# A change to a kernel

A Trainium2 kernel in raw Bass. Each change is traced through the code before it is run; then its result is given, and at the end why.

## The inputs

From the reference program:

~~~python
D_MODEL = 2048
BATCH = 1
SEQ = 256
DEPTH = 2
N_EVEN = (DEPTH + 1) // 2
N_ODD = DEPTH // 2
N_MEM = 256
RMS_EPS = 1e-6
D_FF = 4 * D_MODEL
DN_HEADS = 8
DN_HEAD_DIM = 128
DN_WIDTH = DN_HEADS * DN_HEAD_DIM
DN_CONV = 3
DN_CHUNK = 64
SC_WIDTH = D_MODEL - DN_WIDTH
SC_CONV = 3
EV_IN = 4 * DN_WIDTH + 4 * DN_HEADS + 3 * SC_WIDTH
EV_OUT = DN_WIDTH + SC_WIDTH
DSA_PATTERNS = ((128, 1), (512, 4), (2048, 16))
DSA_GROUPS = len(DSA_PATTERNS)
DSA_HEADS_PER_GROUP = 4
DSA_HEAD_DIM = 128
DSA_HEADS = DSA_GROUPS * DSA_HEADS_PER_GROUP
DSA_QKV = DSA_HEADS * DSA_HEAD_DIM
DSA_OUT = DSA_HEADS_PER_GROUP * DSA_HEAD_DIM
REL_BUCKETS = 32
REL_MAX_DIST = 1024
NEG_INF = -1e30
RW_HEADS = 8
RW_HEAD_DIM = 64
RW_WIDTH = RW_HEADS * RW_HEAD_DIM
RW_DECAY_LORA = 64
RW_AAA_LORA = 64
RW_GATE_LORA = 128
RW_SPLITS = (RW_WIDTH, RW_WIDTH, RW_WIDTH, RW_DECAY_LORA, RW_DECAY_LORA, RW_AAA_LORA, RW_AAA_LORA, RW_GATE_LORA)
RW_IN = sum(RW_SPLITS)
RW_GN_EPS = 64e-5
XA_HEADS = 4
~~~

The reference program's inputs, by name, type and shape:

~~~text
x: float32 [1, 256, 2048]
mem: float32 [1, 256, 2048]
rel_bias: float32 [32, 12]
norm_mix: float32 [2, 2048]
norm_xattn: float32 [2, 2048]
norm_mem: float32 [2, 2048]
norm_ffn: float32 [2, 2048]
xa_wq: float32 [2, 2048, 512]
xa_wk: float32 [2, 2048, 512]
xa_wv: float32 [2, 2048, 512]
xa_wo: float32 [2, 512, 2048]
xa_qn: float32 [2, 128]
xa_kn: float32 [2, 128]
ffn_w1: float32 [2, 2048, 8192]
ffn_w2: float32 [2, 8192, 2048]
ev_w_in: float32 [1, 2048, 7200]
ev_w_out: float32 [1, 2048, 2048]
dn_conv: float32 [1, 3072, 3]
dn_a_log: float32 [1, 2, 8]
dn_dt_bias: float32 [1, 2, 8]
dn_norm: float32 [1, 128]
sc_conv: float32 [1, 1024, 3]
od_w_in: float32 [1, 2048, 6528]
od_w_out: float32 [1, 1024, 2048]
ca_qn: float32 [1, 128]
ca_kn: float32 [1, 128]
rw_mu: float32 [1, 1920]
rw_w0: float32 [1, 2, 512]
rw_w2: float32 [1, 2, 64, 512]
rw_a0: float32 [1, 2, 512]
rw_a2: float32 [1, 2, 64, 512]
rw_g2: float32 [1, 128, 512]
rw_k_k: float32 [1, 512]
rw_k_a: float32 [1, 512]
rw_r_k: float32 [1, 8, 64]
rw_ln_w: float32 [1, 512]
rw_ln_b: float32 [1, 512]
~~~

## The kernel

This version passes the check below. Parts that the changes do not touch are left out, as marked.

~~~python
from contextlib import ExitStack
import concourse.bass as bass
from concourse import mybir
P = 128
D = 2048
S = 256
NT = S // P
KD = D // P
RAW = 4
SPLIT = 4
AHEAD = SPLIT
UNIT = 1024
# ... lines 13 to 21 left out
MULT, ADD, SUB, MAX = ALU.mult, ALU.add, ALU.subtract, ALU.max
# ... lines 23 to 34 left out
RW_W = RW_H * RW_N
RW_F = RW_W // P
# ... lines 37 to 40 left out
LEVELS = 7
# ... lines 42 to 52 left out
    at, chunk, unit = {}, 0, 0
    for name, chunks, units in GEMMS:
        at[name] = (chunk, unit)
# ... lines 56 to 71 left out
    at, n = {}, 0
    for name, width in table:
        at[name] = slice(n, n + width)
# ... lines 75 to 78 left out
        self.engine, self.sem, self.n = engine, sem, 0
# ... lines 80 to 83 left out
def build(nc, x_in, mem_in, stream, small, wide, masks, bias_table, rel_bias, bias_line, bias_rows, x_out):
# ... lines 85 to 89 left out
    with ctx:
        def sem(name):
            return ctx.enter_context(nc.semaphore(name))
        at = [1152]
# ... lines 94 to 124 left out
        aux = bank[4:]
# ... lines 126 to 135 left out
        def W(at, *shape):
            return view(work, at, *shape)
        def H(at, *shape):
            return view(hwork, at, *shape)
        def R(at, *shape):
            return view(rwork, at, *shape)
        def four(ap):
            return ap[:, :].rearrange("p (m n) -> p m n", n=P)
        def const_of(name, i, width=P):
            return const[:, C[name].start + i * width:C[name].start + (i + 1) * width]
        ident = const[:, C["ident"]]
# ... lines 147 to 166 left out
        s_xo, s_xoh, s_xoT = sem("s_xo"), sem("s_xoh"), sem("s_xoT")
        s_uh, s_u = sem("s_uh"), sem("s_u")
        s_ysp, s_abw = sem("s_ysp"), sem("s_abw")
        s_gqk = sem("s_gqk")
# ... lines 171 to 176 stand in the diff
        s_dss, s_cum, s_cumv, s_dms, s_dsd, s_dE, s_stats = (
            sem(n) for n in ("s_dss", "s_cum", "s_cumv", "s_dms", "s_dsd", "s_dE", "s_stats"))
        s_pre, s_diff, s_D, s_eg, s_AT, s_qtg, s_vb = (
            sem(n) for n in ("s_pre", "s_diff", "s_D", "s_eg", "s_AT", "s_qtg", "s_vb"))
# ... lines 181 to 192 left out
        s_wide, s_rw, s_rtanh, s_rwm, s_rlw0, s_lw, s_rgm, s_rgs, s_ram, s_ra, s_rvt, s_rv = (
            sem(n) for n in ("s_wide", "s_rw", "s_rtanh", "s_rwm", "s_rlw0", "s_lw", "s_rgm", "s_rgs", "s_ram", "s_ra", "s_rvt", "s_rv"))
# ... lines 195 to 202 left out
        NORM_NO = {name: i for i, name in enumerate(NORMS)}
# ... lines 204 to 224 left out
        def pe_keep_busy(out, n):
            for _ in range(n):
                nc.tensor.matmul(out[:, 0:256], lhsT=ident, rhs=const[:, 0:256], start=True, stop=True)
        def write_hi(act, u, turn=0):
# ... lines 229 to 233 left out
            nc.scalar.activation(split_hi[:, u % SPLIT], raw[:, b % RAW, (u % 2) * UNIT:(u % 2 + 1) * UNIT],
                                 ACT.Copy).then_inc(s_hi, 1)
        def write_lo(dve, u, turn=0):
            b = u // 2
            dve.wait_ge(s_hi, turn * FF_UNITS + (u + 1))
            nc.vector.tensor_tensor(split_lo[:, u % SPLIT], raw[:, b % RAW, (u % 2) * UNIT:(u % 2 + 1) * UNIT],
                                    f32(split_hi[:, u % SPLIT]), SUB).then_inc(s_lo, 1)
# ... lines 241 to 309 left out
        def _(sp):
# ... lines 311 to 318 left out
            sp.dma_start(bias_rows.rearrange("h p n -> p h n"),
                         bias_line.unsqueeze(0).broadcast_to([P, DSA_H, 512])).then_inc(s_bias_out, 16)
# ... lines 321 to 329 left out
        def pe_norm(pe, name, before=()):
            n, e = NORM_NO[name], SCALED.index(name) + 1
            pe.wait_ge(s_xn, e)
            for sem_, value in before:
# ... lines 334 to 434 left out
        def take_row_chunk(act, name, c, dst):
# ... lines 436 to 438 left out
            for t in range(NT):
                nc.scalar.activation(dst(t), banks[t][:, :], ACT.Copy).then_inc(taken, 1)
        def act_memory_root(act, l):
            act.wait_ge(s_mk_ms, l + 1)
            _, mk_ms, mk_sd, _ = mk_st[l]
            nc.scalar.activation(mk_sd, mk_ms, ACT.Sqrt).then_inc(s_mk_sd, 1)
        def act_memory_keys(act, l):
            for b in range(2):
                act.wait_ge(s_mk_tr, 2 * l + b + 1)
                nc.scalar.activation(mem_kT[l][:, 2 * b:2 * b + 2, :], aux[2 + b][:, :].rearrange("p (h s) -> p h s", s=S),
                                     ACT.Copy).then_inc(s_mkT, 1)
        def dve_memory_squares(dve, l):
            mk_ss, mk_ms, _, _ = mk_st[l]
# ... lines 452 to 458 left out
        def dve_memory_keys(dve, l):
            _, _, mk_sd, mk_r = mk_st[l]
# ... lines 461 to 545 left out
        def pt_out(b):
            t, hp = b // 2, b % 2
            dst = xpT[:, :, 2 * hp:2 * hp + 2, t * P:(t + 1) * P].rearrange("p m i s -> p i m s")
            return dst, aux[b][:, :].rearrange("p (i m s) -> p i m s", i=2, s=P)
        def act_out_cross(act, l, out_name):
# ... lines 551 to 611 left out
            for t in range(NT):
                nc.scalar.activation(mem_v[l][:, t, :], banks[t][:, :], ACT.Copy, scale=mm_rs[:, t:t + 1]).then_inc(taken, 1)
            for n, b in enumerate(XB):
# ... lines 615 to 617 left out
                dst, src = pt_out(b)
# ... lines 619 to 621 left out
            for b in range(2):
                act.wait_ge(s_xo, 2 * l + b + 1)
                nc.scalar.activation(oT_hi[:, 2 * b:2 * b + 2, :], aux[b][:, :].rearrange("p (h s) -> p h s", s=S),
                                     ACT.Copy).then_inc(s_xoh, 1)
# ... lines 626 to 634 left out
        def dve_out_cross(dve, l, out_name):
# ... lines 636 to 688 left out
            for n, b in enumerate(XB):
# ... lines 690 to 692 left out
                dst, src = pt_out(b)
                nc.vector.tensor_copy(dst, src).then_inc(s_xpt_d, 1)
            for b in range(2):
                dve.wait_ge(s_xoh, 2 * l + b + 1)
                nc.vector.tensor_tensor(oT_lo[:, 2 * b:2 * b + 2, :], aux[b][:, :].rearrange("p (h s) -> p h s", s=S),
                                        f32(oT_hi[:, 2 * b:2 * b + 2, :]), SUB).then_inc(s_xoT, 1)
# ... lines 699 to 734 left out
        def act_ffn(act, l):
            name = f"ffn{l}"
            hi_upto(act, starts[name][1] + AHEAD)
            def one_turn(turn, last):
                for c in range(FF_CHUNKS):
                    split_in_turn(write_hi, act, l, c, turn, last)
                    if c >= 4:
                        continue
# ... lines 743 to 758 left out
        def dve_ffn(dve, l):
            name = f"ffn{l}"
            lo_upto(dve, starts[name][1] + AHEAD)
            def one_turn(turn, last):
                for c in range(FF_CHUNKS):
                    split_in_turn(write_lo, dve, l, c, turn, last)
                    if c < 4:
                        dve.wait_ge(s_uh, turn * 4 + (4 * FF_TURNS * l + c + 1))
                        nc.vector.tensor_tensor(u_lo[:, 4 * c:4 * c + 4, :].rearrange("p k s -> p (k s)"), usq[:, c],
                                                f32(u_hi[:, 4 * c:4 * c + 4, :].rearrange("p k s -> p (k s)")), SUB).then_inc(s_u, 1)
                        continue
                    banks, taken = chunk_banks(name, c)
                    dve.wait_ge(s_used, turn * FF_UNITS + chunk_done(name, c))
                    for t in range(NT):
                        cols = x[:, t, (c - 4) * 512:(c - 3) * 512]
                        nc.vector.scalar_tensor_tensor(out=cols, in0=banks[t][:, :], scalar=linv[:, t:t + 1], in1=cols,
# ... lines 775 to 781 stand in the diff
                return ap.rearrange("p m (n two s) -> p m n two s", two=2, s=size)[:, :, :, int(right)]
            return ap.rearrange("p (n two s) -> p n two s", two=2, s=size)[:, :, int(right)]
        def level_mask(d, level):
            i = C["level"].start + (d * LEVELS + level) * P
            return const[:, i:i + P].unsqueeze(1).broadcast_to([P, 4, P])
        def nth(group, level, d, first=0, count=LEVELS):
            return (group * count + level - first) * 2 + d + 1
        def iv_p_of(group, level, d):
# ... lines 790 to 867 stand in the diff
        yscT = W(10240, 8, S)
        G = 12288
        stage = [W(G + 1032 * i, 4, S + 2) for i in range(2)]
        conv = [W(G + 2064 + 1024 * i, 4, S) for i in range(2)]
        cgate = W(G + 4112, 4, S)
        abT = W(17408, S)[0:32]
        dn_vT = W(6144, DN_H, S)
        q_sq, k_sq = H(0, DN_H, S), H(2048, NT, DN_H, P)
        dn_AT = [R(2048, 2, 4, P), W(G, 2, 4, P)]
        dn_Tt = [R(1024, 2, 4, P), W(G + 2048, 2, 4, P)]
        QKT = [R(0, 2, 4, P), H(0, 2, 4, P)]
# ... lines 879 to 886 stand in the diff
        def stat(at, n=32):
            return st[:, 128 + at:128 + at + n].rearrange("p (t n) -> p t n", t=NT)
        abv, beta, xb, ax, soft, decay_g = stat(0, 64), stat(64), stat(96), stat(128), stat(160), stat(192)
# ... lines 890 to 902 left out
        def pe_even(pe):
# ... lines 904 to 906 left out
            for k in range(KD):
                cols = slice(32 * k, 32 * k + 32)
# ... lines 909 to 915 left out
            for t in range(NT):
                m = nc.tensor.transpose(aux[1][:, 32 * t:32 * t + 32], abT[:, t * P:(t + 1) * P], ident[0:32, 0:32])
# ... lines 918 to 927 left out
            for b in range(8):
                for t in range(NT):
                    for i in range(2):
                        src = (dn_kT, dn_vT)[b // 4][:, 2 * (b % 4) + i, t * P:(t + 1) * P]
                        m = nc.tensor.transpose(bank[b][:, (2 * t + i) * P:(2 * t + i + 1) * P], src, ident)
# ... lines 933 to 935 left out
            for t in range(NT):
                for kind, masks_ in enumerate(((1, 3), (2, 0))):
# ... lines 938 to 954 left out
            for hp in range(DN_GROUPS):
                def between(slot):
                    if hp and slot < 5:
# ... lines 958 to 964 stand in the diff
                if u not in (2, 3):
                    return
                pe.wait_ge(s_y, u - 1)
                for b in range(2 * u - 4, 2 * u - 2):
                    for i in range(2):
                        for t in range(NT):
                            m = nc.tensor.transpose(aux[b][:, (2 * i + t) * P:(2 * i + t + 1) * P],
                                                    y_tok[:, t, 2 * b + i, :], ident)
# ... lines 973 to 980 left out
        def pe_delta_pre(pe, hp, d):
# ... lines 982 to 987 left out
            for i in range(2):
                for t in range(NT):
                    h, cols = 2 * hp + i, slice((2 * i + t) * P, (2 * i + t + 1) * P)
                    tile = slice(t * P, (t + 1) * P)
                    g_col = decay_g[:, t, 8 * d + h:8 * d + h + 1].broadcast_to([P, P])
                    b_col = brk[:, t, 8 * d + h:8 * d + h + 1].broadcast_to([P, P])
                    products = [(b[0], g_col, const_of("causal", 2 * d + 1)), (b[1], b_col, ident)]
# ... lines 995 to 1000 left out
        def pe_delta_tail(pe, hp, step):
            Tt = dn_Tt[hp % 2]
            at = lambda d, i: slice((2 * d + i) * P, (2 * d + i + 1) * P)
            both = [(d, i) for d in range(2) for i in range(2)]
            if step == 0:
                nxt = min(hp + 1, DN_GROUPS - 1)
                pe.wait_ge(s_AT, 2 * nxt + 2)
# ... lines 1008 to 1013 stand in the diff
                m.then_inc(s_vn1, 1)
            elif step == 1:
                pe.wait_ge(s_vn1s, hp + 1)
# ... lines 1017 to 1026 left out
            elif step == 3:
                pe.wait_ge(s_R, hp + 1)
                for d, i in both:
                    m = nc.tensor.matmul(bank[3][:, at(d, i)], lhsT=Tt[:, d, 2 * i + 1 - FIRST[d]], rhs=vb2[:, d, i],
# ... lines 1031 to 1044 left out
        def act_even(act):
            nc.scalar.activation(ab_hi[:, :], par[:, Q["ab_w"]], ACT.Copy).then_inc(s_abw, 1)
# ... lines 1047 to 1053 left out
            def silu(c):
                act.wait_ge(s_cv, c + 1)
                dst = (dn_qT, dn_kT, dn_vT)[c // 2][:, 4 * (c % 2):4 * (c % 2) + 4, :]
                nc.scalar.activation(dst, conv[c % 2], ACT.Silu).then_inc(s_silu, 1)
            for c in range(6):
# ... lines 1059 to 1065 left out
                for b in range(2):
                    nc.scalar.activation(stage[c % 2][:, 2 * b:2 * b + 2, 1:S + 1],
                                         banks[b][:, :].rearrange("p (h s) -> p h s", s=S), ACT.Copy).then_inc(taken, 1)
# ... lines 1069 to 1077 left out
            for half in range(2):
# ... lines 1079 to 1084 left out
                for b in range(2):
                    nc.scalar.activation(cgate[:, 2 * b:2 * b + 2, :], banks[b][:, :].rearrange("p (h s) -> p h s", s=S),
                                         ACT.Copy).then_inc(taken, 1)
# ... lines 1088 to 1091 left out
            for b in range(4):
                act.wait_ge(s_kvt, b + 1)
                dst = dn_k.rearrange("p t (h e) -> p t h e", e=P)[:, :, 2 * b:2 * b + 2, :]
                nc.scalar.activation(dst, bank[b][:, :].rearrange("p (t h e) -> p t h e", t=NT, e=P),
                                     ACT.Copy).then_inc(s_kv_a, 1)
# ... lines 1097 to 1102 left out
            for hp in range(DN_GROUPS):
                def between(level):
# ... lines 1105 to 1114 left out
            for b in range(4):
                nc.scalar.activation(hT_hi[:, 8 + 2 * b:10 + 2 * b, :], yscT[:, 2 * b:2 * b + 2, :], ACT.Copy).then_inc(s_ysp, 1)
# ... lines 1117 to 1120 left out
            for b in range(4):
                act.wait_ge(s_yt, b + 1)
                nc.scalar.activation(hT_hi[:, 2 * b:2 * b + 2, :], aux[b][:, :].rearrange("p (h s) -> p h s", s=S),
                                     ACT.Copy).then_inc(s_ysp, 1)
# ... lines 1125 to 1132 left out
        def act_delta_tail(act, hp, steps):
            for step in steps:
                ready, src, dst, done = ((s_vn1, 0, vn1, s_vn1s), (s_S, 1, S1, s_Ss), (s_vn2, 3, vn2, s_vn2s))[step]
                act.wait_ge(ready, hp + 1)
                nc.scalar.activation(dst.rearrange("p d i e -> p (d i) e"), four(bank[src]), ACT.Copy).then_inc(done, 1)
# ... lines 1138 to 1152 left out
        def dve_even(dve):
# ... lines 1154 to 1158 left out
            nc.vector.tensor_tensor(ab_lo[:, :], par[:, Q["ab_w"]], f32(ab_hi[:, :]), SUB).then_inc(s_abw, 1)
# ... lines 1160 to 1171 left out
            for c in range(6):
                _, taken = chunk_banks("ev_qkv", c)
# ... lines 1174 to 1212 left out
            for b in range(4):
                dst = dn_v.rearrange("p t (h e) -> p t h e", e=P)[:, :, 2 * b:2 * b + 2, :]
                nc.vector.tensor_copy(dst, bank[4 + b][:, :].rearrange("p (t h e) -> p t h e", t=NT, e=P)).then_inc(s_kv_d, 1)
# ... lines 1216 to 1237 left out
            for hp in range(DN_GROUPS):
                def between(level):
# ... lines 1240 to 1251 left out
            for b in range(4):
                dve.wait_ge(s_ysp, b + 1)
                nc.vector.tensor_tensor(hT_lo[:, 8 + 2 * b:10 + 2 * b, :], yscT[:, 2 * b:2 * b + 2, :],
                                        f32(hT_hi[:, 8 + 2 * b:10 + 2 * b, :]), SUB).then_inc(s_yT, 1)
# ... lines 1256 to 1268 left out
            for b in range(4):
                dve.wait_ge(s_ysp, b + 5)
                nc.vector.tensor_tensor(hT_lo[:, 2 * b:2 * b + 2, :], aux[b][:, :].rearrange("p (h s) -> p h s", s=S),
                                        f32(hT_hi[:, 2 * b:2 * b + 2, :]), SUB).then_inc(s_yT, 1)
# ... lines 1273 to 1275 left out
        def dve_delta_diff(dve, hp, d):
            b = pre_banks(hp, d)
            dve.wait_ge(s_pre, 2 * hp + d + 1)
            for m, t, j, _ in each_of(hp, d):
                i_ = nc.vector.scalar_tensor_tensor(out=Dm[:, d, m], in0=b[0][:, m * P:(m + 1) * P],
                                                    scalar=cum[:, t, j:j + 1], in1=const_of("neg", d), op0=SUB, op1=ADD)
            i_.then_inc(s_diff, 1)
        def dve_delta_masks(dve, hp, d):
            b = pre_banks(hp, d)
            dve.wait_ge(s_D, 2 * hp + d + 1)
            dve_step(nc.vector.tensor_tensor(DB[:, d], Dm[:, d], four(b[1]), MULT))
            for m, t, _, kh in each_of(hp, d):
                nc.vector.scalar_tensor_tensor(out=QKT[hp % 2][:, d, m], in0=bank[3][:, m * P:(m + 1) * P],
                                               scalar=dn_rn[:, t, kh:kh + 1], in1=Dm[:, d, m], op0=MULT, op1=MULT)
            for m, t, _, kh in each_of(hp, d):
                i_ = nc.vector.scalar_tensor_tensor(out=dn_AT[hp % 2][:, d, m], in0=bank[2][:, m * P:(m + 1) * P],
# ... lines 1292 to 1303 left out
        def dve_delta_out(dve, hp):
# ... lines 1305 to 1311 left out
            own = slice(2 * hp, 2 * hp + 2)
            dve_step(nc.vector.tensor_tensor(o_sq, o_tok[:, :, own, :], o_tok[:, :, own, :], MULT))
            dve_step(nc.vector.reduce_sum(o_ss.rearrange("p (t h) -> p t h", t=NT)[:, :, own], o_sq, AX_X))
        def pool_delta_values(pool, hp):
            if hp:
                pool.wait_ge(s_o, hp)
            for d in range(2):
                t1, t2 = FIRST[d], 1 - FIRST[d]
                for dst, src, t, w in ((vb1, dn_v, t1, beta), (vb2, dn_v, t2, beta), (kd1, dn_k, t1, kds)):
                    v = src[:, t, 2 * hp * P:(2 * hp + 2) * P].rearrange("p (i e) -> p i e", e=P)
                    m = nc.gpsimd.tensor_tensor(dst[:, d], v, lanes(per_dir(w, t, d, hp), P), MULT)
            m.then_inc(s_vb, 1)
        def pool_delta_pre(pool, hp, d):
            t2 = 1 - FIRST[d]
            pool.wait_ge(s_AT, 2 * hp + d + 1)
            AT = dn_AT[hp % 2]
            for level in range(2):
                pool_inv_mask(pool, hp, [AT[:, 0], AT[:, 1]], dn_inv[hp % 2], level, d)
            pool.wait_ge(s_eg, 2 * hp + d + 1)
            nc.gpsimd.tensor_tensor(qTg[hp % 2][:, d], dn_qT[:, 2 * hp:2 * hp + 2, t2 * P:(t2 + 1) * P], eg[:, d],
# ... lines 1332 to 1342 stand in the diff
                        pool_delta_values(pool, hp)
                if hp + 1 < DN_GROUPS:
                    for d in range(2):
                        pool_delta_pre(pool, hp + 1, d)
# ... lines 1347 to 1360 left out
        def act_bias(act):
            act.dma_start(rel[0:N_BUCKETS], rel_bias).then_inc(s_bt_in, 16)
            act.dma_start(btab, bias_table.rearrange("b (g n) -> b g n", g=DSA_G)).then_inc(s_bt_in, 16)
            for g in range(DSA_G):
                act.wait_ge(s_bias_m, g + 1)
                nc.scalar.activation(brow[:, g, :], aux[g][0:DSA_HG, :], ACT.Copy).then_inc(s_bias_s, 1)
# ... lines 1367 to 1374 left out
        bias, oPT = H(0, NT, DSA_H, S), H(6144, 2, 6, P)
# ... lines 1376 to 1464 left out
        def act_window(act):
            act.wait_ge(s_gqk, 2)
            for c in range(3):
# ... lines 1468 to 1472 left out
                for b in range(2):
                    v = banks[b][:, :].rearrange("p (h s) -> p h s", s=S)
                    nc.scalar.activation(oq_sq[:, c % 2, 2 * b:2 * b + 2, :], v, ACT.Square)
                    nc.scalar.activation(oq[:, 4 * c + 2 * b:4 * c + 2 * b + 2, :], v, ACT.Copy, scale=gca).then_inc(taken, 1)
# ... lines 1477 to 1485 left out
            for c in range(4):
# ... lines 1487 to 1491 left out
                for b in range(2):
                    n = 1 if (c, b) == (3, 1) else 2
                    nc.scalar.activation(rstage[c % 2][:, 2 * b:2 * b + n, 1:S + 1],
                                         banks[b][:, 0:n * S].rearrange("p (h s) -> p h s", s=S), ACT.Copy).then_inc(taken, 1)
# ... lines 1496 to 1502 left out
            for b in range(0, 6, 2):
                act.wait_ge(s_okt, b + 1)
                nc.scalar.activation(okT[:, 2 * b:2 * b + 2, :], aux[b % 4][:, :].rearrange("p (h s) -> p h s", s=S),
                                     ACT.Copy).then_inc(s_okT_a, 1)
# ... lines 1507 to 1514 left out
            for n, (hg, t) in enumerate(ITEMS):
# ... lines 1516 to 1521 left out
                nc.scalar.activation(oPT[:, p, 4:6, :], aux[2 * p + 1][:, 0:256].rearrange("p (m s) -> p m s", s=P),
                                     ACT.Copy).then_inc(s_optT, 1)
# ... lines 1524 to 1526 left out
                nc.scalar.activation(ycT[:, hg, t * P:(t + 1) * P], bank[p][:, 0:P], ACT.Copy).then_inc(s_oyc, 1)
        def dve_window(dve):
# ... lines 1529 to 1587 left out
            for n, (hg, t) in enumerate(ITEMS):
# ... lines 1589 to 1595 left out
                if n >= len(ITEMS) - RW_F:
                    f = n - (len(ITEMS) - RW_F)
# ... lines 1598 to 1605 left out
        rT, krT, vrT, wagT = W(9216, RW_F, S), W(10240, RW_F, S), W(11264, RW_F, S), W(12288, 3, S)
        rstage = [W(13056 + 1032 * i, 4, S + 2) for i in range(2)]
        ln_wb = W(17664, 2, RW_W)
        kk0T, ksqT, kmsT, krsT = (R(1024 * i, RW_F, S) for i in range(4))
        kkT, rv, lw, gout = W(0, RW_F, S), W(1024, NT, RW_W), W(2048, NT, 2, RW_W), W(4096, NT, RW_W)
        kdT, aT = W(5120, 2, RW_F, S), W(7168, 2, RW_F, S)
        wide_w = W(13056, 2560)
        w2, a2, g2, w0 = (wide_w[:, WD[n]] for n in ("w2", "a2", "g2", "w0"))
        rpr = W(16640, RW_F, S)
        MAT = [V(0, 2, 4, 4, P) for V in (R, H)]
        RA = [V(4096, 2, NT, 2, P) for V in (R, H)]
# ... lines 1617 to 1624 stand in the diff
        y_add = mem_kT[1].rearrange("p h s -> p (h s)").rearrange("p (t n) -> p t n", t=NT)
        mid_w, side_w = st[:, 336:351], st[:, 352:367]
        one_ka = st[:, 368:372]
        bon = st[:, 376:392].rearrange("p (t h) -> p t h", t=NT)
# ... lines 1629 to 1632 left out
        def pe_rwkv(pe):
# ... lines 1634 to 1645 left out
            for b in range(2):
                for t in range(NT):
                    for i in range(2):
                        m = nc.tensor.transpose(bank[6 + b][:, (2 * t + i) * P:(2 * t + i + 1) * P],
                                                vrT[:, 2 * b + i, t * P:(t + 1) * P], ident)
                m.then_inc(s_rvt, 1)
# ... lines 1652 to 1664 left out
            for t in range(NT):
                for f in range(RW_F):
# ... lines 1667 to 1677 left out
            for f in range(RW_F):
                def between(slot):
                    if f and slot < 6:
                        pe_rwkv_tail(pe, f - 1, slot)
                    if f + 1 < RW_F and slot == CUM_SLOT:
# ... lines 1683 to 1689 stand in the diff
                pe.wait_ge(s_y, b + 3)
                for i in range(2):
                    for t in range(NT):
                        m = nc.tensor.transpose(aux[b][:, (2 * i + t) * P:(2 * i + t + 1) * P],
                                                Ytok[:, t, (2 * b + i) * P:(2 * b + i + 1) * P], ident)
# ... lines 1695 to 1712 left out
        def pe_rwkv_pairs(pe, f, d):
# ... lines 1714 to 1720 left out
            for t in range(NT):
                for j, lhs in enumerate((btl[f % 2], ktl[f % 2])):
                    for i in range(2):
                        bk = pair_banks(f, d)[2 * i + t]
                        rows = slice(64 * i, 64 * i + 64)
                        m = nc.tensor.matmul(bk[:, j * 256:(j + 1) * 256], lhsT=lhs[rows, d, t, :],
                                             rhs=RA[f % 2][rows, d, t].rearrange("p k s -> p (k s)"), start=True, stop=True)
                        if j:
                            m.then_inc(s_rM, 1)
        def pe_rwkv_tail(pe, f, step):
            Tt, mat, ra = rw_Tt[f % 2], MAT[f % 2], RA[f % 2]
            both = [(d, i) for d in range(2) for i in range(2)]
            at = lambda d, i: slice((2 * d + i) * RW_N, (2 * d + i + 1) * RW_N)
            if step == 0:
                pe.wait_ge(s_rMAT, 8 * min(f + 2, RW_F))
                for d in range(2):
                    for j, src in enumerate((btl[f % 2], ktl[f % 2])):
                        m = nc.tensor.transpose(bank[2][:, (2 * d + j) * P:(2 * d + j + 1) * P], src[:, d, FIRST_T[d], :], ident)
                m.then_inc(s_rbt, 1)
                for d, i in both:
                    t1, h = FIRST_T[d], 2 * f + i
                    m = nc.tensor.matmul(bank[3][:, at(d, i)], lhsT=mat[:, d, 2 * i + t1, 2],
                                         rhs=rv[:, t1, h * RW_N:(h + 1) * RW_N], start=True, stop=True)
# ... lines 1744 to 1749 stand in the diff
                                         start=True, stop=True)
                m.then_inc(s_vn1, 1)
            elif step == 2:
# ... lines 1753 to 1769 left out
            elif step == 4:
                pe.wait_ge(s_R, f + 5)
                for d, i in both:
                    m = nc.tensor.matmul(bank[2][:, at(d, i)], lhsT=Tt[:, d, 2 * i + 1 - FIRST_T[d]], rhs=Z2[:, d, i],
# ... lines 1774 to 1791 left out
        def act_rwkv(act):
            act.dma_start(wide_w, wide[:, 0:2560]).then_inc(s_wide, 16)
            for t in range(NT):
                act.wait_ge(s_rgm, t + 1)
                nc.scalar.activation(gout[:, t, :], bank[4 + t][:, :], ACT.Copy).then_inc(s_rgs, 1)
# ... lines 1797 to 1807 left out
            for f in range(RW_F):
                def between(level):
# ... lines 1810 to 1813 left out
                    if f + 1 == RW_F and level == 4:
                        act.wait_ge(s_o, 4 + RW_F - 1)
                        hi_upto(act, starts["od_out"][1] + AHEAD)
                    if f + 1 == RW_F and level == 5:
                        act.wait_ge(s_oms, RW_F)
# ... lines 1819 to 1822 left out
            act.wait_ge(s_o, 4 + RW_F)
            for b in range(2):
                nc.scalar.activation(hT_hi[:, 2 * b:2 * b + 2, :], ycT[:, 2 * b:2 * b + 2, :], ACT.Copy).then_inc(s_ysp, 1)
            for b in range(2):
                if b:
                    act.wait_ge(s_oms, RW_F + 1)
                    nc.scalar.activation(norm_of(gsd, 3, 1), norm_of(gms, 3, 1), ACT.Sqrt).then_inc(s_osd, 1)
                act.wait_ge(s_yt, b + 5)
                nc.scalar.activation(hT_hi[:, 4 + 2 * b:6 + 2 * b, :], aux[b][:, :].rearrange("p (h s) -> p h s", s=S),
                                     ACT.Copy).then_inc(s_ysp, 1)
# ... lines 1833 to 1839 left out
        def act_rwkv_tail(act, f, level):
            c4 = lambda v: v.rearrange("p d i e -> p (d i e)")
            if level == 1:
                act.wait_ge(s_rbt, f + 1)
                nc.scalar.activation(BK.rearrange("p d k c -> p (d k) c"), four(bank[2]), ACT.Copy).then_inc(s_rBK, 1)
                act.wait_ge(s_rz1, f + 1)
                nc.scalar.activation(c4(Z1), bank[3][:, 0:256], ACT.Copy).then_inc(s_rz1s, 1)
            ready, src, dst, scale, done = ((s_vn1, 3, U1, -1.0, s_vn1s), (s_kS, 3, Z2, 1.0, s_R),
                                            (s_vn2, 2, U2, -1.0, s_vn2s))[level - 1]
            act.wait_ge(ready, f + 5)
            nc.scalar.activation(c4(dst), bank[src][:, 0:256], ACT.Copy, scale=scale).then_inc(done, 1)
# ... lines 1851 to 1862 left out
        def dve_rwkv(dve):
# ... lines 1864 to 1870 left out
            for b in range(2):
                dve.wait_ge(s_rvt, b + 1)
# ... lines 1873 to 1895 left out
            for f in range(RW_F):
                def between(level):
# ... lines 1898 to 1910 left out
            for b in range(2):
                dve.wait_ge(s_ysp, b + 9)
                nc.vector.tensor_tensor(hT_lo[:, 2 * b:2 * b + 2, :], ycT[:, 2 * b:2 * b + 2, :],
                                        f32(hT_hi[:, 2 * b:2 * b + 2, :]), SUB).then_inc(s_yT, 1)
            dve_rwkv_out(dve, RW_F - 1)
            dve_rwkv_norm(dve, 3, 1, 3)
            for b in range(2):
                dve.wait_ge(s_ysp, b + 11)
                nc.vector.tensor_tensor(hT_lo[:, 4 + 2 * b:6 + 2 * b, :], aux[b][:, :].rearrange("p (h s) -> p h s", s=S),
                                        f32(hT_hi[:, 4 + 2 * b:6 + 2 * b, :]), SUB).then_inc(s_yT, 1)
# ... lines 1921 to 1931 left out
        def dve_rwkv_pairs(dve, f, d):
            for n, m_ in enumerate((0, 2, 1, 3)):
                dve.wait_ge(s_rM, 8 * f + 4 * d + n + 1)
                i0 = C["causal"].start + 256 * d
                mask = const[:, i0:i0 + 256].unsqueeze(1).broadcast_to([P, 2, 256])
                nc.vector.tensor_tensor(MAT[f % 2][:, d, m_].rearrange("p (two k) s -> p two (k s)", two=2),
                                        pair_banks(f, d)[m_][:, :].rearrange("p (two k) -> p two k", two=2),
                                        mask, MULT).then_inc(s_rMAT, 1)
# ... lines 1940 to 1945 left out
        def dve_rwkv_out(dve, f):
# ... lines 1947 to 1953 left out
            dve_step(nc.vector.tensor_tensor(y, y, wide_of(gmean, f, 1), SUB))
# ... lines 1955 to 1959 left out
        def wide_of(v, f, n):
            return norm_of(v, f, n).unsqueeze(3).broadcast_to([P, NT, 2 * n, RW_N])
        def y_heads(v, f, n):
            return v[:, :, f * P:(f + n) * P].rearrange("p t (h e) -> p t h e", e=RW_N)
        def dve_rwkv_norm(dve, f, n, root):
            dve.wait_ge(s_osd, root)
            dve.wait_ge(s_gnw, 1)
            y, own = y_heads(Ytok, f, n), slice(f * P, (f + n) * P)
# ... lines 1968 to 1976 left out
        def pool_norm_weights(pool, step):
            row = lambda j: ln_wb[:, j].unsqueeze(1).broadcast_to([P, NT, RW_W])
# ... lines 1979 to 1989 left out
                pool_step(nc.gpsimd.tensor_tensor(y_add, y_add, gout, MULT))
            else:
                nc.gpsimd.tensor_tensor(gout, gout, row(0), MULT).then_inc(s_gnw, 1)
# ... lines 1993 to 1998 stand in the diff
            pool_rwkv_pre(pool, 0)
            for f in range(RW_F):
                AT = [MAT[f % 2][:, d, :, 0, :] for d in range(2)]
                for d in range(2):
# ... lines 2003 to 2010 stand in the diff
                    if f < 2 and level in (2, 3):
                        pool_norm_weights(pool, 2 * f + level - 2)
            pool.wait_ge(iv_t, nth(7, LEVELS - 1, 1))
# ... lines 2014 to 2023 left out
        def after(name):
            return starts[name][0] + dict((n, c) for n, c, _ in GEMMS)[name]
        @block.tensor
        def _(pe):
# ... lines 2028 to 2031 left out
            pe_norm(pe, "mix0", before=[(s_bias_s, DSA_G)])
# ... lines 2033 to 2036 left out
            pe_norm(pe, "mix1", before=[(s_xoT, 2)])
# ... lines 2038 to 2040 left out
        def _(act):
# ... lines 2042 to 2053 left out
        def _(dve):
# ... lines 2055 to 2066 left out
        def _(pool):
# ... lines 2068 to 2074 left out
    at, n = columns(CONST_COLS)
# ... lines 2076 to 2078 left out
    level = np.zeros((P, 2, LEVELS, P), np.float32)
# ... lines 2080 to 2106 left out
def kernel(**inputs):
# ... lines 2108 to 2128 left out
    starts, _, n_units = gemm_starts()
# ... lines 2130 to 2136 left out
    for name, _, _ in GEMMS:
        u = starts[name][1]
        if name.startswith("ffn"):
# ... lines 2140 to 2144 left out
            got = np.concatenate(parts)
        elif name in ("ev_qkv", "ev_sc", "od_q", "od_rw", "xa_q0", "xa_q1"):
            got = column_units(matrices[name])
        else:
            got = row_units(matrices[name])
# ... lines 2150 to 2152 left out
    rows = lambda v: np.broadcast_to(v.reshape(1, -1), (P, v.size))
    at, n = columns(PARAM_COLS)
# ... lines 2155 to 2170 left out
    at, n = columns(WIDE_COLS)
# ... lines 2172 to 2191 left out
~~~

## The check

Each version is built for the chip and then run in the instruction-level simulator with its race detector on. The run must end, and the outputs must be finite and agree with the reference within bounds. A version can fail by a data race, a semaphore race, a deadlock, NaN or inf, wrong values, a read of memory that it has not written, or a refusal by the build. The simulator fills memory that was never written with NaN and refuses most reads of bytes that still belong to an earlier tile.

## Change 1, to the kernel above

~~~diff
--- before.py
+++ after.py
@@ -171,6 +171,7 @@
         s_out = sem("s_out")
         iv_mt = [sem("iv_mt0"), sem("iv_mt1")]
         iv_p, iv_ps, iv_q, iv_t, iv_tt = (sem(n) for n in ("iv_p", "iv_ps", "iv_q", "iv_t", "iv_tt"))
+        iv_f, iv_clear = sem("iv_f"), sem("iv_clear")
         s_ab, s_abv, s_ax, s_sp, s_g = (sem(n) for n in ("s_ab", "s_abv", "s_ax", "s_sp", "s_g"))
         s_cv, s_silu = sem("s_cv"), sem("s_silu")
         s_dsq, s_kvt, s_kv_a, s_kv_d = sem("s_dsq"), sem("s_kvt"), sem("s_kv_a"), sem("s_kv_d")
@@ -775,7 +776,9 @@
                                                        op0=MULT, op1=ADD).then_inc(taken, 1)
             run_turns(dve, l, one_turn)
             next_lo[0] += FF_TURNS * FF_UNITS
-        SMALL = 5
+        SMALL, MASKS, HALF = 5, LEVELS - 1, P // 2
+        HALVES = [slice(0, HALF), slice(HALF, P)]
+        SIDES = [(HALVES[0], HALVES[1]), (HALVES[1], HALVES[0])]
         def side_of(ap, level, right):
             size = 1 << level
             if len(ap.shape) == 3:
@@ -790,78 +793,110 @@
             return nth(group, level, d, 1, LEVELS - 1)
         def pool_inv_mask(pool, group, AT, views, level, d):
             MT = views[3]
-            n = group * LEVELS + level
+            n = group * MASKS + level
             if n >= len(MT):
-                before, its_level = divmod(n - len(MT), LEVELS)
+                before, its_level = divmod(n - len(MT), MASKS)
                 pool.wait_ge(iv_p if its_level else iv_t,
                              iv_p_of(before, its_level, d) if its_level else nth(before, 0, d))
             nc.gpsimd.tensor_tensor(MT[n % len(MT)][:, d], AT[d], level_mask(d, level), MULT).then_inc(iv_mt[d], 1)
-        def pe_inv_level(pe, group, views, level, between):
-            T, Tt, Pm, MT = views
+        def pe_inv_level(pe, group, views, AT, level, between):
+            T, Tt, Pm, MT, _ = views
             for d in range(2):
-                pe.wait_ge(iv_mt[d], group * LEVELS + level + 1)
                 pe.wait_ge(iv_t, nth(group, level - 1, d))
-                for m in range(4):
-                    i = nc.tensor.matmul(aux[d][:, m * P:(m + 1) * P], lhsT=MT[(group * LEVELS + level) % len(MT)][:, d, m],
-                                         rhs=T[:, d, m], start=True, stop=True)
+                if level < MASKS:
+                    pe.wait_ge(iv_mt[d], group * MASKS + level + 1)
+                    mask = MT[(group * MASKS + level) % len(MT)]
+                    for m in range(4):
+                        for rows in HALVES:
+                            i = nc.tensor.matmul(aux[d][rows, m * HALF:(m + 1) * HALF], lhsT=mask[rows, d, m, rows],
+                                                 rhs=T[rows, d, m, :], start=True, stop=True)
+                else:
+                    left, right = SIDES[d]
+                    for m in range(4):
+                        i = nc.tensor.matmul(aux[d][right, m * HALF:(m + 1) * HALF], lhsT=AT[d][left, m, right],
+                                             rhs=T[left, d, m, :], start=True, stop=True)
                 i.then_inc(iv_p, 1)
             between(2 * level - 2)
             for d in range(2):
                 pe.wait_ge(iv_ps, iv_p_of(group, level, d))
-                if level <= SMALL:
-                    pe.wait_ge(iv_tt, nth(group, level - 1, d, 0, SMALL))
+                if level == MASKS:
+                    left, right = SIDES[d]
+                    for m in range(4):
+                        i = nc.tensor.matmul(aux[2 + d][left, m * HALF:(m + 1) * HALF], lhsT=Pm[right, d, m, :],
+                                             rhs=Tt[right, d, m, :], start=True, stop=True)
+                    i.then_inc(iv_q, 1)
+                    continue
+                pe.wait_ge(iv_tt, nth(group, level - 1, d, 0, SMALL))
                 for m in range(4):
-                    for j, (lhsT, rhs, needed) in enumerate((
-                            (Tt[:, d, m], side_of(Pm[:, d, m], level, d == 1), level < LEVELS - 1),
-                            (Pm[:, d, m], side_of(Tt[:, d, m], level, d == 0), level >= SMALL))):
-                        if not needed:
-                            continue
-                        at = (4 * j + m) * 64
-                        out = aux[2 + d][:, at:at + 64].rearrange("p (n s) -> p n s", s=1 << level)
-                        i = nc.tensor.matmul(out, lhsT=lhsT, rhs=rhs, start=True, stop=True)
+                    for j in range(2 if level == SMALL else 1):
+                        for rows in HALVES:
+                            lhsT, rhs = ((Tt[rows, d, m, :], side_of(Pm[rows, d, m], level, d == 1)),
+                                         (Pm[rows, d, m, :], side_of(Tt[rows, d, m], level, d == 0)))[j]
+                            at = (4 * j + m) * 32
+                            out = aux[2 + d][rows, at:at + 32].rearrange("p (n s) -> p n s", s=1 << level)
+                            i = nc.tensor.matmul(out, lhsT=lhsT, rhs=rhs, start=True, stop=True)
                 i.then_inc(iv_q, 1)
             between(2 * level - 1)
-        def pe_inv(pe, group, views, between, busy):
+        def pe_inv(pe, group, views, AT, between, busy):
             if group == 0:
                 pe.wait_ge(s_AT, 1)
             elif group == 4:
                 pe.wait_ge(s_rMAT, 4)
             pe_keep_busy(aux[0] if group else bank[0], busy)
             for level in range(1, LEVELS):
-                pe_inv_level(pe, group, views, level, between)
+                pe_inv_level(pe, group, views, AT, level, between)
         def act_inv(act, group, views, between):
-            Pm = views[2]
+            _, Tt, Pm, _, Tf = views
             for level in range(1, LEVELS):
                 for d in range(2):
                     act.wait_ge(iv_p, iv_p_of(group, level, d))
                     if iv_p_of(group, level, d) > 2:
                         act.wait_ge(iv_q, iv_p_of(group, level, d) - 2)
-                    nc.scalar.activation(Pm[:, d], four(aux[d]), ACT.Copy).then_inc(iv_ps, 1)
+                    rows = SIDES[d][1] if level == MASKS else slice(0, P)
+                    nc.scalar.activation(Pm[rows, d], aux[d][rows, 0:4 * HALF].rearrange("p (m n) -> p m n", n=HALF),
+                                         ACT.Copy).then_inc(iv_ps, 1)
+                if level == MASKS:
+                    for d in range(2):
+                        act.wait_ge(iv_t, nth(group, SMALL, d))
+                        for rows in HALVES:
+                            m = nc.scalar.activation(Tf[rows, d, :, rows], Tt[rows, d], ACT.Copy)
+                    m.then_inc(iv_f, 1)
                 between(level)
         def dve_inv(dve, group, views, between):
-            T, Tt, Pm, MT = views
+            T, Tt, Pm, MT, Tf = views
             flat = lambda v: v.rearrange("p m s -> p (m s)")
             for level in range(LEVELS):
                 for d in range(2):
                     if level == 0:
-                        dve.wait_ge(iv_mt[d], group * LEVELS + 1)
-                        eye = ident.unsqueeze(1).broadcast_to([P, 4, P])
-                        nc.vector.tensor_tensor(Tt[:, d], eye, MT[group * LEVELS % len(MT)][:, d], SUB).then_inc(iv_tt, 1)
+                        dve.wait_ge(iv_mt[d], group * MASKS + 1)
+                        mask = MT[group * MASKS % len(MT)]
+                        if group:
+                            dve.wait_ge(iv_f, group)
+                        for rows in HALVES:
+                            eye = ident[rows, rows].unsqueeze(1).broadcast_to([HALF, 4, HALF])
+                            i = nc.vector.tensor_tensor(Tt[rows, d], eye, mask[rows, d, :, rows], SUB)
+                        i.then_inc(iv_tt, 1)
                         dve.wait_ge(iv_tt, nth(group, 0, d, 0, SMALL))
                         nc.vector.transpose(flat(T[:, d]), flat(Tt[:, d])).then_inc(iv_t, 1)
                         continue
                     dve.wait_ge(iv_q, iv_p_of(group, level, d))
-                    for j, (dst, right, needed) in enumerate(((T, d == 1, level < LEVELS - 1), (Tt, d == 0, level >= SMALL))):
-                        if not needed:
-                            continue
+                    if level == MASKS:
+                        left, right = SIDES[d]
+                        nc.vector.tensor_scalar(Tf[left, d, :, right],
+                                                aux[2 + d][left, 0:4 * HALF].rearrange("p (m n) -> p m n", n=HALF),
+                                                -1.0, None, MULT).then_inc(iv_t, 1)
+                        continue
+                    for j, (dst, right) in enumerate(((T, d == 1), (Tt, d == 0))[:2 if level == SMALL else 1]):
                         v = side_of(dst[:, d], level, right)
-                        got = aux[2 + d][:, j * 256:(j + 1) * 256].rearrange("p (m n s) -> p m n s", m=4, s=1 << level)
+                        got = aux[2 + d][:, j * P:(j + 1) * P].rearrange("p (m n s) -> p m n s", m=4, s=1 << level)
                         i = nc.vector.tensor_tensor(v, v, got, SUB)
                     i.then_inc(iv_t, 1)
                     if level < SMALL:
                         dve.wait_ge(iv_t, nth(group, level, d))
                         nc.vector.transpose(flat(Tt[:, d]), flat(T[:, d])).then_inc(iv_tt, 1)
                 between(level)
+        def pool_clear(Tf):
+            return nc.gpsimd.memset(Tf, 0.0)
         dn_qT, dn_kT = W(0, DN_H, S), W(2048, DN_H, S)
         dn_k, dn_v = W(4096, NT, DN_W), W(6144, NT, DN_W)
         gate = W(8192, NT, DN_W)
@@ -879,8 +914,8 @@
         Dm, DB = R(3072, 2, 4, P), R(4096, 2, 4, P)
         qTg = [H(1024, 2, 2, P), H(1536, 2, 2, P)]
         eg, vb1, vb2, kd1, vn1, vn2, S1 = (H(2048 + 512 * i, 2, 2, P) for i in range(7))
-        dn_inv = [(W(G + 1024, 2, 4, P), Tt, W(G + 3072, 2, 4, P), [W(G + 4096, 2, 4, P), W(G + 5120, 2, 4, P), H(6144, 2, 4, P)])
-                  for Tt in dn_Tt]
+        dn_inv = [(W(G + 1024, 2, 4, HALF), W(G + 1536, 2, 4, HALF), W(G + 3072, 2, 4, HALF),
+                   [W(G + 4096, 2, 4, P), W(G + 5120, 2, 4, P), H(6144, 2, 4, P)], Tt) for Tt in dn_Tt]
         o_tok = W(6144, NT, DN_H, P)
         o_sq = H(5632, NT, 2, P)
         y_tok = W(G + 2048, NT, DN_H, P)
@@ -958,7 +993,7 @@
                         pe_delta_tail(pe, hp - 1, slot)
                     if hp + 1 < DN_GROUPS and slot in PRE_SLOT:
                         pe_delta_pre(pe, hp + 1, PRE_SLOT.index(slot))
-                pe_inv(pe, hp, dn_inv[hp % 2], between, 5 if hp else 8)
+                pe_inv(pe, hp, dn_inv[hp % 2], [dn_AT[hp % 2][:, d] for d in range(2)], between, 5 if hp else 8)
             for step in range(5):
                 pe_delta_tail(pe, DN_GROUPS - 1, step)
             def turn_heads(u):
@@ -1008,6 +1043,8 @@
                 pe.wait_ge(s_eg, 2 * nxt + 2)
                 pe.wait_ge(s_vb, hp + 1)
                 pe.wait_ge(iv_t, nth(hp, LEVELS - 1, 1))
+                pe.wait_ge(iv_f, hp + 1)
+                pe.wait_ge(iv_clear, 1)
                 for d, i in both:
                     m = nc.tensor.matmul(bank[0][:, at(d, i)], lhsT=Tt[:, d, 2 * i + FIRST[d]], rhs=vb1[:, d, i],
                                          start=True, stop=True)
@@ -1332,11 +1369,14 @@
                                     MULT).then_inc(s_qtg, 1)
         def pool_even(pool):
             pool.wait_ge(s_stats, 1)
+            for Tf in dn_Tt:
+                m = pool_clear(Tf)
+            m.then_inc(iv_clear, 1)
             for d in range(2):
                 pool_delta_pre(pool, 0, d)
             for hp in range(DN_GROUPS):
                 AT = dn_AT[hp % 2]
-                for level in range(2, LEVELS):
+                for level in range(2, MASKS):
                     for d in range(2):
                         pool_inv_mask(pool, hp, [AT[:, 0], AT[:, 1]], dn_inv[hp % 2], level, d)
                     if level == 4:
@@ -1617,8 +1657,8 @@
         btl, ktl = ([V(at, 2, NT, P) for V in (R, H)] for at in (5120, 5632))
         rw_Tt = [R(6144, 2, 4, P), W(11264, 2, 4, P)]
         Fx, BK = H(6144, 2, NT, 3, P), H(7680, 2, 2, P)
-        rw_inv = [(W(10240, 2, 4, P), Tt, W(12288, 2, 4, P), [W(13312 + 1024 * i, 2, 4, P) for i in range(3)])
-                  for Tt in rw_Tt]
+        rw_inv = [(W(10240, 2, 4, HALF), W(10752, 2, 4, HALF), W(12288, 2, 4, HALF),
+                   [W(13312 + 1024 * i, 2, 4, P) for i in range(3)], Tt) for Tt in rw_Tt]
         Z1, U1, Z2, U2 = (W(16384 + 256 * i, 2, 2, RW_N) for i in range(4))
         SD = W(17408, 2, P)
         Ytok, y_sq = mem_v[0], mem_v[1]
@@ -1683,7 +1723,7 @@
                         pe_rwkv_cum(pe, f + 1)
                     if f + 1 < RW_F and slot in PAIR_SLOT:
                         pe_rwkv_pairs(pe, f + 1, PAIR_SLOT.index(slot))
-                pe_inv(pe, 4 + f, rw_inv[f % 2], between, 8 if f else 4)
+                pe_inv(pe, 4 + f, rw_inv[f % 2], [MAT[f % 2][:, d, :, 0, :] for d in range(2)], between, 8 if f else 4)
             for step in range(6):
                 pe_rwkv_tail(pe, RW_F - 1, step)
             def turn_heads(b):
@@ -1744,6 +1784,8 @@
                 m.then_inc(s_rz1, 1)
             elif step == 1:
                 pe.wait_ge(iv_t, nth(4 + f, LEVELS - 1, 1))
+                pe.wait_ge(iv_f, 5 + f)
+                pe.wait_ge(iv_clear, 2)
                 pe.wait_ge(s_rz1s, f + 1)
                 for d, i in both:
                     m = nc.tensor.matmul(bank[3][:, at(d, i)], lhsT=Tt[:, d, 2 * i + FIRST_T[d]], rhs=Z1[:, d, i],
@@ -1993,6 +2035,10 @@
         def pool_odd(pool):
             pool.wait_ge(s_kk, 1)
             pool.wait_ge(s_kd, 1)
+            pool.wait_ge(s_rvt, 2)
+            for Tf in rw_Tt:
+                m = pool_clear(Tf)
+            m.then_inc(iv_clear, 1)
             for d in range(2):
                 m = nc.gpsimd.tensor_tensor(aT[:, d], aT[:, d], kkT, MULT)
             pool_step(m)
@@ -2003,8 +2049,8 @@
                     pool.wait_ge(s_rMAT, 8 * f + 4 * d + 4)
                     for level in range(2):
                         pool_inv_mask(pool, 4 + f, AT, rw_inv[f % 2], level, d)
-                for level in range(2, LEVELS):
-                    if level == LEVELS - 1 and f + 1 < RW_F:
+                for level in range(2, MASKS):
+                    if level == MASKS - 1 and f + 1 < RW_F:
                         pool_rwkv_pre(pool, f + 1)
                     for d in range(2):
                         pool_inv_mask(pool, 4 + f, AT, rw_inv[f % 2], level, d)
~~~

### Trace

1. Hunks in order.
- New semaphores `iv_f`, `iv_clear`.
- `MASKS`=6, `HALF`=64, `HALVES`, `SIDES`.
- `pool_inv_mask`: slot index by `MASKS`.
- `pe_inv_level`: levels 1–5 split into two 64-row matmuls into `aux[d]` and `aux[2+d]`; level 6 reads `AT` unmasked.
- `act_inv`: `Pm` 64 wide; at level 6 copies `Tt` into `Tf`, increments `iv_f`.
- `dve_inv`: level 0 by halves, waits `iv_f`; level 6 writes `Tf[left, d, :, right]`.
- `pool_clear`: memset of `Tf`.
- `dn_inv`: T at G+1024, Tt at G+1536, Pm at G+3072, 512 words each; `Tf`=`dn_Tt`.
- `pe_even` passes `dn_AT`; `pe_delta_tail` waits `iv_f`, `iv_clear`.
- `pool_even`: clears `dn_Tt`, levels 2–5.
- `rw_inv`: T 10240, Tt 10752, Pm 12288; `Tf`=`rw_Tt`.
- `pe_rwkv` passes `MAT[..][:, d, :, 0, :]`; tail waits.
- `pool_odd`: waits `s_rvt` 2, clears `rw_Tt`, levels 2–5.

2. Space. T, Tt and Pm lie inside ranges the old T and Pm held (13312–14336, 15360–16384; 10240–11264, 12288–13312). Nothing grows.

3. Counts. Pool writes levels 0–5, six `iv_mt[d]` increments per group. PE at group 1, level 1 waits 6+1+1=8, the second mask of group 1; DVE waits 7, its first. Slot reuse: n=3 waits `iv_t` ≥ `nth(0,0,d)`=d+1, after DVE read slot 0; n=7 gives divmod(4,6)=(0,4), waiting `iv_p_of(0,4,d)`=7+d, the reader of slot 1; n=47 gives (7,2). `iv_t` stays at 14 per group, `iv_tt` at 10, `iv_p`, `iv_ps` and `iv_q` at 12. At level 5 `iv_tt` ≥ `nth(group,4,d,0,5)`=10·group+9+d is reached. `iv_f` rises once per group: 1–4 even, 5–8 odd, matching `hp + 1` and `5 + f`. All waits can be met.

4. Can ACT's new wait deadlock? It waits `iv_t` ≥ `nth(group,5,d)`, which needs `iv_q` of level 5, which needs ACT's own earlier `iv_ps`. PE's level-6 first matmuls already waited for that value. No cycle forms.

5. Shapes and values. Level 1, rows 64:128: `mask[rows,d,m,rows]` is 64×64, `T[rows,d,m,:]` 64×64, output `aux[d][64:128, m*64:…]`. Operands and output start at 0 or 64, legal tile positions. Second product: `at` runs to (4+3)·32+32=256; DVE reads `j*P:(j+1)*P` as 4×32. The masks of levels below 6 lie inside 64-blocks, so the split drops only zeros. DVE's transpose works on 32×32 blocks of a 256-wide row; levels below 5 keep to 32-blocks. Level 6, d=0: P = `AT[left,right]`ᵀ·T_left on partitions 64:128; then Pmᵀ·Tt_right on partitions 0:64, negated into `Tf[left,:,right]`. The old code updated `side_of(Tt, level, d == 0)`, the right columns for d=0, from zero. The two agree.

6. Do the two halves collide in one bank? `for rows in HALVES` issues a matmul with row tile 0 and one with row tile 64 back to back into `aux[d]`, with no wait. The Trainium skill, "PSUM — Partial Sum Buffer", quotes AWS that different row tiles must not use one bank at once, and reports the error measured for one bank × quadrant. Here the first writes partitions 0:64 (quadrants 0,1) and the second 64:128 (quadrants 2,3), so the measured condition is not met. `start=True` clears bits only on written quadrants, and nothing accumulates. Across levels quadrants change row tile, for example `aux[0][64:128]`: row tile 64 at level 5, row tile 0 at level 6. Between them PE waits `iv_t` ≥ `nth(group,5,0)`, which follows `iv_q` ← `iv_ps` ← `iv_p`. Group 1 level 1 likewise waits `iv_t` of its level 0. The per-bank wording leaves a risk; the per-quadrant rule closes it.

7. `pe_keep_busy(aux[0])` at group 1 writes `aux[0][:, 0:256]` full height straight after level 6. ACT's read of `aux[0][right]` is covered by `pe.wait_ge(iv_ps, …)` before the second products, and the level-6 write to `aux[0]` completed before that `iv_ps`.

8. Shared Tt. It is now one buffer for all groups. Readers at level 6 of group g: ACT's copy and PE's `rhs=Tt[right,…]`. DVE's level-0 write in group g+1 follows `dve.wait_ge(iv_f, group)` and its own `wait_ge(iv_q, …)` at level 6. ACT's read follows `iv_t` of level 5, attached to the `Tt` update (j=1, the last). Both directions are ordered.

9. `Tf` writers against the memset. Neither ACT nor DVE waits `iv_clear`. Pool issues the memsets first, `iv_clear` on the last, then masks that increment `iv_mt[d]`; ACT's copy follows `iv_p` of level 6, downstream of `iv_mt`. The memset and the later pool mask touch different bytes, and the Trainium skill, "GPSIMD Engine Reference", gives strict order per core with completion needing all eight cores, so the mask's completion implies each core finished its memset. The writers come after the clear. The zero block `Tf[right,d,:,left]` is never rewritten, so one clear serves both uses; PE waits `iv_clear` before reading it.

10. `Tf` against its previous reader. Group 2 writes `dn_Tt[0]`, read by `pe_delta_tail(0)` in steps 0 and 3, slots 0–4 of group 1. Those matmuls precede group 2's level-6 matmuls; matmuls complete in program order, and `iv_p`, `iv_q` carry that to ACT and DVE.

11. Do the clears hit live data? Even layer: `dn_Tt[1]` is 14336–15360, overlapping `stage[1]` (to 14352) and `conv[0]` (14352–15376); `dn_Tt[0]` is R 1024–2048. The clear follows `s_stats` ≥ 1 only. The statistics use `dn_rn` and come after the silu outputs of q and k; the last silu to read `conv[0]` is `silu(4)`, which feeds `dn_vT`, whose transposes precede `s_kv_d` in `dve_even`. The short-convolution use of `stage`, `conv`, `cgate` and the line raising `s_stats` are left out; the printed order places the statistics block after them in `dve_even`. `y_tok` at G+2048 is written after the tails.

12. Odd layer: `rw_Tt[1]`=W 11264–12288 is `vrT`; `pool.wait_ge(s_rvt, 2)` covers PE's transposes of it. Other readers of `vrT` are not printed; values are kept in `rv`. `rw_Tt[0]`=R 6144–7168 lies above `btl`, `ktl` and outside `krsT` (to 4096). The new Tt at 10752 lies in `krT`, where old T was written at the same level 0.

13. `AT` at level 6. PE now reads it directly and later than pool did. The next writer of `dn_AT[hp % 2]` is `dve_delta_masks(hp+2)`, behind `s_pre` of a later PE instruction; for `MAT`, behind `s_rM`. Its writer is covered through `iv_mt`, since pool waited `s_AT` or `s_rMAT`. One dtype point: `dn_AT[0]` and `MAT` live in `R`/`H` views while T is a `W` view, so `lhsT` and `rhs` may differ in dtype. The tail already pairs `Tt`/`mat` from mixed R, W, H views with H and W operands, which indicates one common dtype; the definitions are left out.

14. Weighing. No fault is certain on the printed lines. Remaining risks, in order: the clear of `dn_Tt[1]` over `conv[0]` behind `pool.wait_ge(s_stats, 1)`, the two row tiles sharing a bank on separate quadrants, and `Tf` writers ordered after the memset through `iv_mt`. The riskiest new access with a printed guard is the clear of `vrT`'s bytes, closed by `pool.wait_ge(s_rvt, 2)`. A pass is expected, with a data race the likeliest alternative.

Verdict before the run: it passes the check (chance of passing: 57 in 100).

### Result

The version passed the check. It also gave the right result on a Trainium2 chip.

## Why change 1 passed

A near version failed with a data race:

~~~text
RaceCondition: Serialization hazard (Pool instruction with Q7 core 0 writing SBUF partitions 64-79 then Pool instruction with Q7 core 4 writing SBUF partitions 64-79): the earlier instruction is Pool instruction #8 and engine Pool is only synchronized with Pool instructions through #5 when the current instruction issues; two Q7 cores both reading, or both writing, the same 16 SBUF partitions at the same time can corrupt data and hang the Pool engine (seen on trn2 hardware). Make the Pool engine wait for the earlier instruction's completion before it issues the current one.
Earlier instruction:
[cut]
~~~

From that version to this one:

~~~diff
--- before.py
+++ after.py
@@ -897,8 +897,5 @@
                 between(level)
         def pool_clear(Tf):
-            for d in range(2):
-                left, right = SIDES[d]
-                m = nc.gpsimd.memset(Tf[right, d, :, left], 0.0)
-            return m
+            return nc.gpsimd.memset(Tf, 0.0)
         dn_qT, dn_kT = W(0, DN_H, S), W(2048, DN_H, S)
         dn_k, dn_v = W(4096, NT, DN_W), W(6144, NT, DN_W)
~~~

The fragile place was the new `pool_clear`. In the passing code `nc.gpsimd.memset(Tf, 0.0)` covers all 128 partitions, like the Pool masks after it.

The near version cleared only `Tf[right, d, :, left]`, 64 partitions at a time: 64:128 for d=0, 0:64 for d=1. The message shows Q7 core 0 writing partitions 64-79 in Pool instruction #8, then core 4 writing them with no wait. The earlier one is likely a d=0 memset starting at partition 64. The later one is likely a full-height write in `pool_delta_pre`, whose masks wait on `s_AT`, not on the memsets.

The deciding rule comes from the message: two Q7 cores must not write the same 16 partitions unsynchronized. The Trainium skill, "GPSIMD Engine Reference", agrees that consecutive Pool instructions are no barrier between cores.

With full-height operands each partition group keeps one core, so per-core order holds. The extra zeros are harmless: ACT and DVE overwrite three blocks later, and `iv_clear` guards PE's read. The chip run gave the right result; the near version on a chip: not run.

The trace in hindsight. Step 9 decided it: per-core order between the memsets and the later masks. It never said that the memset is full height, and it passed over the Pool-to-Pool hazard that sank the near version.

Steps 11 and 12 rested on left-out lines (the increment of `s_stats`, other readers of `vrT`); the dtype point of step 13 was a guess. The simulator pass settles these three for the checker. Step 6's two row tiles in one bank drew no race report and gave a right result in one chip run, which does not cover every timing.

To carry over. When a change adds a GpSimd instruction, check whether an operand starts at a partition other than 0; if so, check that a wait on its completion or an explicit drain stands before the next Pool instruction in which another Q7 core does the same (both reading, or both writing) to the same 16 partitions.
